# Rescheduling of the per-head step slots in the gated delta-net phase, with the q, k and output norm multiplies split into slots of their own

A Trainium2 kernel in raw Bass, reviewed for correctness before it was run.

## The reference

~~~python
import jax, jax.numpy as jnp
from jax import lax
import numpy as np
D_MODEL = 1024
BATCH = 1
SEQ = 1024
DEPTH = 2
D_PLE = 256
N_MIXERS = 2
GDN_HEADS = 8
GDN_DK = 128
GDN_DV = 128
GDN_CONV = 4
GDN_CHUNK = 64
GDN_QK = GDN_HEADS * GDN_DK
GDN_V = GDN_HEADS * GDN_DV
GDN_IN = 2 * GDN_QK + 2 * GDN_V + 2 * GDN_HEADS
FOX_HEADS = 16
FOX_DH = 64
FOX_BLOCK = 128
FOX_W = FOX_HEADS * FOX_DH
FOX_IN = 4 * FOX_W + FOX_HEADS
N_GDN = (DEPTH + 1) // 2
N_FOX = DEPTH // 2
DN_ALPHA = (2 * DEPTH) ** 0.25
DN_BETA = (8 * DEPTH) ** -0.25
LN_EPS = 1e-5
RMS_EPS = 1e-6
kernel_name = 'hybrid_gdn_fox_deepnorm_ple'
F32 = jnp.float32
def layer_norm(x, g, b):
    xf = x.astype(F32)
    mu = jnp.mean(xf, -1, keepdims=True)
    var = jnp.mean(jnp.square(xf - mu), -1, keepdims=True)
    return ((xf - mu) * lax.rsqrt(var + LN_EPS) * g + b).astype(x.dtype)
def rms_norm(x, g):
    xf = x.astype(F32)
    return (xf * lax.rsqrt(jnp.mean(xf * xf, -1, keepdims=True) + RMS_EPS) * g).astype(x.dtype)
def l2_normalize(x):
    xf = x.astype(F32)
    return xf * lax.rsqrt(jnp.sum(xf * xf, -1, keepdims=True) + RMS_EPS)
def causal_depthwise_conv(x, w):
    K, C = w.shape
    return lax.conv_general_dilated(x, w[:, None, :].astype(x.dtype), window_strides=(1,),
                                    padding=[(K - 1, 0)], dimension_numbers=('NWC', 'WIO', 'NWC'),
                                    feature_group_count=C)
def gated_delta_rule(q, k, v, beta, g):
    B, S, H, dk = q.shape
    dv = v.shape[-1]
    C = GDN_CHUNK
    N = S // C
    def to_chunks(t):
        return t.astype(F32).reshape(B, N, C, H, *t.shape[3:]).swapaxes(2, 3)
    q = to_chunks(q) * (dk ** -0.5)
    k = to_chunks(k)
    v = to_chunks(v)
    beta = to_chunks(beta)
    g = jnp.cumsum(to_chunks(g), axis=-1)
    causal = jnp.tril(jnp.ones((C, C), bool))
    strict = jnp.tril(jnp.ones((C, C), bool), -1)
    decay = jnp.exp(jnp.where(causal, g[..., :, None] - g[..., None, :], -jnp.inf))
    kb = k * beta[..., None]
    L = jnp.where(strict, jnp.einsum('bnhid,bnhjd->bnhij', kb, k) * decay, 0.0)
    eye = jnp.eye(C, dtype=F32)
    rhs = jnp.concatenate([v * beta[..., None], kb * jnp.exp(g)[..., None]], axis=-1)
    sol = lax.linalg.triangular_solve(eye + L, rhs, left_side=True, lower=True, unit_diagonal=True)
    u, w = sol[..., :dv], sol[..., dv:]
    a_qk = jnp.where(causal, jnp.einsum('bnhid,bnhjd->bnhij', q, k) * decay, 0.0)
    q_dec = q * jnp.exp(g)[..., None]
    k_dec = k * jnp.exp(g[..., -1:] - g)[..., None]
    g_last = jnp.exp(g[..., -1])
    def step(state, xs):
        q_c, k_c, u_c, w_c, a_c, gl = xs
        v_new = u_c - jnp.einsum('bhcd,bhde->bhce', w_c, state)
        o_c = jnp.einsum('bhcd,bhde->bhce', q_c, state) + jnp.einsum('bhij,bhje->bhie', a_c, v_new)
        state = state * gl[..., None, None] + jnp.einsum('bhcd,bhce->bhde', k_c, v_new)
        return state, o_c
    xs = tuple(jnp.moveaxis(t, 1, 0) for t in (q_dec, k_dec, u, w, a_qk, g_last))
    s0 = jnp.zeros((B, H, dk, dv), F32)
    _, o = lax.scan(step, s0, xs)
    return o.transpose(1, 0, 3, 2, 4).reshape(B, S, H, dv)
def gdn_mixer(x, w_in, conv_w, a_log, dt_bias, norm_g, w_out):
    B, S, _ = x.shape
    h = x @ w_in
    qkv, z, b_raw, a_raw = jnp.split(h, [2 * GDN_QK + GDN_V, 2 * GDN_QK + 2 * GDN_V,
                                         2 * GDN_QK + 2 * GDN_V + GDN_HEADS], axis=-1)
    qkv = jax.nn.silu(causal_depthwise_conv(qkv, conv_w))
    q, k, v = jnp.split(qkv, [GDN_QK, 2 * GDN_QK], axis=-1)
    q = l2_normalize(q.reshape(B, S, GDN_HEADS, GDN_DK))
    k = l2_normalize(k.reshape(B, S, GDN_HEADS, GDN_DK))
    v = v.reshape(B, S, GDN_HEADS, GDN_DV)
    beta = jax.nn.sigmoid(b_raw.astype(F32))
    g = -jnp.exp(a_log.astype(F32)) * jax.nn.softplus(a_raw.astype(F32) + dt_bias.astype(F32))
    o = gated_delta_rule(q, k, v, beta, g)
    o = rms_norm(o, norm_g) * jax.nn.silu(z.reshape(B, S, GDN_HEADS, GDN_DV).astype(F32))
    return o.reshape(B, S, GDN_V).astype(x.dtype) @ w_out
def forgetting_attention(q, k, v, c):
    B, S, H, Dh = q.shape
    nb = S // FOX_BLOCK
    kf = k.astype(F32)
    vf = v.astype(F32)
    c_t = c.transpose(0, 2, 1)
    q_blocks = (q.astype(F32) * (Dh ** -0.5)).reshape(B, nb, FOX_BLOCK, H, Dh).transpose(1, 0, 3, 2, 4)
    c_blocks = c_t.reshape(B, H, nb, FOX_BLOCK).transpose(2, 0, 1, 3)
    key_pos = jnp.arange(S)
    def one_block(args):
        qb, cb, blk = args
        logits = jnp.einsum('bhtd,bshd->bhts', qb, kf) + cb[..., None] - c_t[:, :, None, :]
        q_pos = blk * FOX_BLOCK + jnp.arange(FOX_BLOCK)
        logits = jnp.where(key_pos[None, :] <= q_pos[:, None], logits, -jnp.inf)
        probs = jax.nn.softmax(logits, axis=-1)
        return jnp.einsum('bhts,bshd->bthd', probs, vf)
    o = lax.map(one_block, (q_blocks, c_blocks, jnp.arange(nb)))
    return o.transpose(1, 0, 2, 3, 4).reshape(B, S, H, Dh)
def fox_mixer(x, w_in, b_f, q_norm_g, k_norm_g, w_out):
    B, S, _ = x.shape
    h = x @ w_in
    q, k, v, z, f_raw = jnp.split(h, [FOX_W, 2 * FOX_W, 3 * FOX_W, 4 * FOX_W], axis=-1)
    q = rms_norm(q.reshape(B, S, FOX_HEADS, FOX_DH), q_norm_g)
    k = rms_norm(k.reshape(B, S, FOX_HEADS, FOX_DH), k_norm_g)
    v = v.reshape(B, S, FOX_HEADS, FOX_DH)
    log_f = jax.nn.log_sigmoid(f_raw.astype(F32) + b_f.astype(F32))
    c = jnp.cumsum(log_f, axis=1)
    o = forgetting_attention(q, k, v, c)
    o = o * jax.nn.silu(z.reshape(B, S, FOX_HEADS, FOX_DH).astype(F32))
    return o.reshape(B, S, FOX_W).astype(x.dtype) @ w_out
def setup_inputs(seed: int = 0) -> dict:
    key = jax.random.key(seed)
    ks = jax.random.split(key, 20)
    nrm = jax.random.normal
    x = nrm(ks[0], (BATCH, SEQ, D_MODEL), F32)
    p = nrm(ks[1], (DEPTH, BATCH, SEQ, D_PLE), F32)
    ln_g = 1.0 + 0.02 * nrm(ks[2], (DEPTH, D_MODEL), F32)
    ln_b = 0.02 * nrm(ks[3], (DEPTH, D_MODEL), F32)
    ple_w_gate = nrm(ks[4], (DEPTH, D_MODEL, D_MODEL), F32) * D_MODEL ** -0.5
    ple_w_proj = nrm(ks[5], (DEPTH, D_PLE, D_MODEL), F32) * D_PLE ** -0.5
    gdn_w_in = nrm(ks[6], (N_GDN, D_MODEL, GDN_IN), F32) * D_MODEL ** -0.5
    gdn_conv_w = nrm(ks[7], (N_GDN, GDN_CONV, 2 * GDN_QK + GDN_V), F32) * GDN_CONV ** -0.5
    gdn_a_log = jnp.log(jax.random.uniform(ks[8], (N_GDN, GDN_HEADS), F32, 1.0, 16.0))
    dt = jnp.exp(jax.random.uniform(ks[9], (N_GDN, GDN_HEADS), F32, np.log(1e-3), np.log(1e-1)))
    gdn_dt_bias = dt + jnp.log(-jnp.expm1(-dt))
    gdn_norm_g = 1.0 + 0.02 * nrm(ks[10], (N_GDN, GDN_DV), F32)
    gdn_w_out = nrm(ks[11], (N_GDN, GDN_V, D_MODEL), F32) * (GDN_V ** -0.5) * DN_BETA
    fox_w_in = nrm(ks[12], (N_FOX, D_MODEL, FOX_IN), F32) * D_MODEL ** -0.5
    fox_b_f = jax.random.uniform(ks[13], (N_FOX, FOX_HEADS), F32, 1.0, 5.0)
    fox_q_norm_g = 1.0 + 0.02 * nrm(ks[14], (N_FOX, FOX_DH), F32)
    fox_k_norm_g = 1.0 + 0.02 * nrm(ks[15], (N_FOX, FOX_DH), F32)
    fox_w_out = nrm(ks[16], (N_FOX, FOX_W, D_MODEL), F32) * (FOX_W ** -0.5) * DN_BETA
    return {'x': x, 'p': p, 'ln_g': ln_g, 'ln_b': ln_b, 'ple_w_gate': ple_w_gate,
            'ple_w_proj': ple_w_proj, 'gdn_w_in': gdn_w_in, 'gdn_conv_w': gdn_conv_w,
            'gdn_a_log': gdn_a_log, 'gdn_dt_bias': gdn_dt_bias, 'gdn_norm_g': gdn_norm_g,
            'gdn_w_out': gdn_w_out, 'fox_w_in': fox_w_in, 'fox_b_f': fox_b_f,
            'fox_q_norm_g': fox_q_norm_g, 'fox_k_norm_g': fox_k_norm_g, 'fox_w_out': fox_w_out}
def reference(x, p, ln_g, ln_b, ple_w_gate, ple_w_proj, gdn_w_in, gdn_conv_w, gdn_a_log,
              gdn_dt_bias, gdn_norm_g, gdn_w_out, fox_w_in, fox_b_f, fox_q_norm_g,
              fox_k_norm_g, fox_w_out):
    for i in range(DEPTH):
        j = i // N_MIXERS
        if i % N_MIXERS == 0:
            y = gdn_mixer(x, gdn_w_in[j], gdn_conv_w[j], gdn_a_log[j], gdn_dt_bias[j],
                          gdn_norm_g[j], gdn_w_out[j])
        else:
            y = fox_mixer(x, fox_w_in[j], fox_b_f[j], fox_q_norm_g[j], fox_k_norm_g[j],
                          fox_w_out[j])
        x = layer_norm(DN_ALPHA * x + y, ln_g[i], ln_b[i])
        gate = jax.nn.sigmoid((x @ ple_w_gate[i]).astype(F32))
        x = x + (gate * (p[i] @ ple_w_proj[i]).astype(F32)).astype(x.dtype)
    return x
_drawn_inputs = setup_inputs
def setup_inputs(seed=0):
    import zlib
    import numpy as np
    out = dict(_drawn_inputs(seed))
    spreads = {}
    factors = {'gdn_norm_g': 8.0, 'fox_q_norm_g': 8.0, 'fox_k_norm_g': 8.0}
    for name, (base, spread) in spreads.items():
        noise = np.random.default_rng([zlib.crc32(name.encode()), seed]).standard_normal(out[name].shape)
        drawn = base * np.exp(spread * noise) if base else spread * noise
        out[name] = __import__('jax').numpy.asarray(drawn.astype(out[name].dtype))
    for name, factor in factors.items():
        out[name] = (out[name] * factor).astype(out[name].dtype)
    return out
~~~

## The kernel before

This version passed the check below.

Parts that the change does not touch are left out, as marked.

~~~python
import numpy as np
from contextlib import ExitStack
import concourse.bass as bass
from concourse import mybir
F32 = mybir.dt.float32
F32R = mybir.dt.float32r
ALU = mybir.AluOpType
ACT = mybir.ActivationFunctionType
P = 128
D = 1024
T = 1024
KT = D // P
NT = T // P
HALF = 512
H = 8
DK = 128
TAPS = 4
BIG = 1e30
RMS_EPS = 1e-6
LN_EPS = 1e-5
ALPHA = float((2 * 2) ** 0.25)
LEVELS = 6
class Phase(ExitStack):
# ... lines 24 to 27 left out
    def sb(self, name, shape, dtype=F32):
        return self.enter_context(self.nc.sbuf_tensor(f"{self.name}_{name}", shape, dtype))
    def ps(self, name, shape):
        return self.enter_context(self.nc.psum_tensor(f"{self.name}_{name}", shape, F32))
    def sem(self, name):
        self.semaphores.append(self.nc.alloc_semaphore(f"{self.name}_{name}"))
# ... lines 34 to 164 left out
                src = turned[half][:].rearrange("p (j t) -> p j t", j=4)
                step(act.activation(xh[:, 4 * half:4 * half + 4, t * P:(t + 1) * P], src, ACT.Copy), high_made)
                if n == 4:
                    act.wait_ge(small_loaded, 48)
                    step(act.activation(ab_hi[:], ab_raw[:], ACT.Copy), gate_high)
            for half in range(2):
                ts = slice(half * HALF, (half + 1) * HALF)
                act.wait_ge(ab_product, half + 1)
                step(act.activation(ab_sb[:, ts], ab_rows[:, ts], ACT.Copy), ab_copied)
            act.wait_ge(ab_made, 1)
            step(act.activation(work[0][:], ab[:, :, 0:H], ACT.Exp, scale=-1.0), exp_beta)
            act.wait_ge(decays_made, 1)
            step(act.activation(work[2][:], work[1][:], ACT.Exp))
            step(act.activation(a_log[:], a_log[:], ACT.Exp), exp_alpha)
            act.wait_ge(g_copied, 2)
            step(act.activation(gates["neg_beta_eg"][:], gates["g"][:], ACT.Exp))
            step(act.activation(gates["k_decay"][:], work[0][:], ACT.Exp))
            step(act.activation(gates["last"][:], totals[:, 0:NT * H].rearrange("p (c h) -> p c h", h=H), ACT.Exp))
            act.wait_ge(g_turned, 1)
            step(act.activation(g_rows[:], rows[0:NT * H, 0:P], ACT.Copy), rows_made)
            step(act.activation(work[4][:], work[0][:], ACT.Copy), e_made)
        @block.vector
        def _(dve):
            step = Step(dve, dve_step)
            for n in range(2 * NT):
                t, half = n // 2, n % 2
                dve.wait_ge(high_made, n + 1)
                src = turned[half][:].rearrange("p (j t) -> p j t", j=4)
                where = (slice(None), slice(4 * half, 4 * half + 4), slice(t * P, (t + 1) * P))
                step(dve.tensor_tensor(xl[where], src, xh[where].bitcast(F32), ALU.subtract), low_made)
                if n == 5:
                    dve.wait_ge(gate_high, 1)
                    step(dve.tensor_tensor(ab_lo[:], ab_raw[:], ab_hi[:].bitcast(F32), ALU.subtract), gate_low)
            bias = dt_bias[:].unsqueeze(1).to_broadcast([P, NT, H])
            dve.wait_ge(exp_beta, 1)
            step(dve.tensor_scalar(work[0][:], work[0][:], 1.0, None, ALU.add))
            step(dve.reciprocal(gates["beta"][:], work[0][:]))
            step(dve.tensor_tensor(work[3][:], ab[:, :, H:2 * H], bias, ALU.add))
            step(dve.scalar_tensor_tensor(work[1][:], work[3][:], -1.0, work[3][:], ALU.mult, ALU.min), decays_made)
            dve.wait_ge(exp_alpha, 1)
            log_one_plus(dve, step, work[2], work[1], work[4], work[0])
            step(dve.scalar_tensor_tensor(work[0][:], work[3][:], 0.0, work[1][:], ALU.max, ALU.add))
            step(dve.scalar_tensor_tensor(work[5][:], work[0][:], -1.0,
                                          a_log[:].unsqueeze(1).to_broadcast([P, NT, H]),
                                          ALU.mult, ALU.mult), g_made)
            dve.wait_ge(g_summed, 1)
            summed = cums[:, 0:NT * H].rearrange("p (c h) -> p c h", h=H)
            total = totals[:, 0:NT * H].rearrange("p (c h) -> p c h", h=H)
            step(dve.tensor_copy(gates["g"][:], summed), g_copied)
            step(dve.tensor_tensor(work[0][:], total, gates["g"][:], ALU.subtract), g_copied)
            dve.wait_ge(e_made, 1)
            step(dve.scalar_tensor_tensor(gates["neg_beta_eg"][:], gates["neg_beta_eg"][:], -1.0,
                                          gates["beta"][:], ALU.mult, ALU.mult))
def log_one_plus(dve, step, y, out, z2, series):
    step(dve.tensor_scalar(z2[:], y[:], 2.0, None, ALU.add))
    step(dve.reciprocal(out[:], z2[:]))
    step(dve.tensor_tensor(y[:], y[:], out[:], ALU.mult))
    step(dve.tensor_tensor(z2[:], y[:], y[:], ALU.mult))
    step(dve.tensor_scalar(series[:], z2[:], 2.0 / 17, None, ALU.mult))
    for odd in (15, 13, 11, 9, 7, 5, 3):
        step(dve.scalar_tensor_tensor(series[:], series[:], 2.0 / odd, z2[:], ALU.add, ALU.mult))
    step(dve.scalar_tensor_tensor(out[:], series[:], 2.0, y[:], ALU.add, ALU.mult))
STEPS = 8 * KT
AT_KK = 1
AT_QK = 2
AT_FIRST = 5
AT_KEYS = 6
AT_VALUES = 7
AT_LEVELS = 10
AT_CHUNKS = 28
AT_O_TAKE = 40
AT_SILU = 42
AT_Q_SUMS = 45
AT_K_SQUARES = 48
AT_K_SUMS = 50
AT_O_SQUARES = 52
AT_DECAYS = 54
AT_O_SUMS = 55
AT_EXP = 57
AT_EG = 60
def delta_net(nc, c, xh, xl, gates, w_in, conv_w, norm_g, g_rows_dram, qkvz_space, o_t):
    with Phase(nc, "gdn") as ph:
        sb, ps, sem = ph.sb, ph.ps, ph.sem
        w_raw = sb("w_raw", [P, 2, KT, P])
        w_hi = sb("w_hi", [P, 2, KT, P], F32R)
        w_lo = sb("w_lo", [P, 2, KT, P], F32R)
        raw = sb("raw", [P, 2, TAPS - 1 + T])
        qkvz = qkvz_space[:].rearrange("p (b n) t -> p b n t", b=2)
        g_rows = sb("g_bc", [P, T])
        lower = sb("lower", [P, T])
        inv = sb("inv", [P, T])
        inv_t = sb("inv_t", [P, T])
        att_t = sb("att_t", [P, T])
        y = sb("y", [P, 2, T // 4])
        k_rows = sb("k_rows", [P, T])
        v_rows = sb("v_rows", [P, T])
        eg = sb("eg", [P, T])
        squares = sb("squares", [P, T])
        rest = sb("rest", [P, P])
        v_new = sb("v_new", [P, P])
        state = sb("state", [P, 2, P])
        taps = sb("taps", [P, TAPS, 3 * H])
        gain = sb("gain", [P, 1])
        eps = sb("gdn_eps", [P, 1])
        unit = [ps(f"unit{n}", [P, HALF]) for n in range(2)]
        w0, w1, w2 = ps("w0", [P, T]), ps("w1", [P, T]), ps("w2", [P, T])
        w_loaded = [sem(f"w_loaded{n}") for n in range(2)]
        g_loaded = sem("g_loaded")
        small = sem("taps_loaded")
        pool_step, act_step, dve_step = sem("gdn_pool_step"), sem("gdn_act_step"), sem("gdn_dve_step")
        w_high, w_low = sem("w_high"), sem("w_low")
        unit_made, unit_taken, conv_made = sem("unit_made"), sem("unit_taken"), sem("conv_made")
        z_ready, v_ready, squared = sem("z_ready"), sem("v_ready"), sem("squared")
        v_turned, bv_made = sem("v_turned"), sem("bv_made")
        o_squared, o_summed, o_rms, o_done = sem("o_squared"), sem("o_summed"), sem("o_rms"), sem("o_done")
        summed, norms, normed = sem("summed"), sem("norms"), sem("normed")
        exponents, decays, eg_made = sem("exponents"), sem("decays"), sem("eg_made")
        k_turned, kd_made = sem("k_turned"), sem("kd_made")
        kk_made, qk_made, att_made = sem("kk_made"), sem("qk_made"), sem("att_made")
        q_decayed, inv2_made, inv2_turned, inv2_copied = sem("q_decayed"), sem("inv2_made"), sem("inv2_turned"), sem("inv2_copied")
        y_product, y_made, x_product, x_made = sem("y_product"), sem("y_made"), sem("x_product"), sem("x_made")
        t_turned, t_copied = sem("t_turned"), sem("t_copied")
        ks_made, rest_made, tr_made, vn_made = sem("ks_made"), sem("rest_made"), sem("tr_made"), sem("vn_made")
        ds_made, s_made, o_made, o_taken = sem("ds_made"), sem("s_made"), sem("o_made"), sem("o_taken")
        block = ph.enter_context(nc.Block())
        def columns(j):
            head, kind = j // 4, j % 4
            return slice(kind * H * DK + head * DK, kind * H * DK + (head + 1) * DK)
        def chunk(n):
            return slice(n * P, (n + 1) * P)
        @block.sync
        def _(sp):
            def load(j):
                if j >= 2:
                    sp.wait_ge(w_low, j - 1)
                sp.dma_start(w_raw[:, j % 2], w_in[:, columns(j)].rearrange("(k p) n -> p k n", p=P)
                             ).then_inc(w_loaded[j % 2], 16)
            load(0)
            with nc.allow_non_contiguous_dma(reason="the taps of a channel on its partition"):
                for tap in range(TAPS):
                    sp.dma_start(taps[:, tap], conv_w[tap].rearrange("(b p) -> p b", p=P)).then_inc(small, 16)
                sp.dma_start(gain[:], norm_g.rearrange("(p n) -> p n", n=1)).then_inc(small, 16)
            load(1)
            for it in range(H + 1):
                if it < H:
# ... lines 310 to 321 left out
            def low_part(j):
                pool.wait_ge(w_high, j + 1)
                step(pool.tensor_tensor(w_lo[:, j % 2], w_raw[:, j % 2], w_hi[:, j % 2].bitcast(F32),
                                        ALU.subtract), w_low)
            low_part(0)
            for it in range(H + 1):
                p = it - 1
                for s in range(STEPS):
                    if it < H and s % 16 == 4 and 4 * it + s // 16 + 1 < 4 * H:
                        low_part(4 * it + s // 16 + 1)
                    if 0 <= p < H and s == AT_QK:
                        pool.wait_ge(qk_made, p + 1)
                        pool.wait_ge(eg_made, p + 1)
                        q = qkvz[:, p % 2, 0]
                        step(pool.tensor_tensor(q, q, eg[:], ALU.mult), q_decayed)
        @block.tensor
        def _(pe):
            def project(it, s):
                u, k = s // KT, s % KT
                n, j, half = 8 * it + u, 4 * it + u // 2, u % 2
                if k == 0:
                    pe.wait_ge(w_low, j + 1)
                    if n >= 2:
                        pe.wait_ge(unit_taken, n - 1)
                out, ts = unit[n % 2][:], slice(half * HALF, (half + 1) * HALF)
                pe.matmul(out, w_hi[:, j % 2, k, :], xh[:, k, ts], start=(k == 0), stop=False)
                pe.matmul(out, w_hi[:, j % 2, k, :], xl[:, k, ts], start=False, stop=False)
                mm = pe.matmul(out, w_lo[:, j % 2, k, :], xh[:, k, ts], start=False, stop=(k == KT - 1))
                if k == KT - 1:
                    mm.then_inc(unit_made, 1)
            def column_sums(outs, src, signal):
                for half, out in enumerate(outs):
                    ts = slice(half * HALF, (half + 1) * HALF)
                    mm = pe.matmul(out, c["ones"][:], src[:, ts], start=True, stop=True)
                mm.then_inc(signal, 1)
            def turn(out, src, signal, chunks):
                for n in chunks:
                    mm = pe.transpose(out[:, chunk(n)], src[:, chunk(n)], c["ident"][:])
                mm.then_inc(signal, 1)
            def head_work(p, s):
                q, k, v = (qkvz[:, p % 2, n] for n in range(3))
                if s == AT_KK:
                    pe.wait_ge(normed, 2 * p + 2)
                    if p:
                        pe.wait_ge(s_made, 9 * p)
                    for n in range(NT):
                        mm = pe.matmul(w2[:, chunk(n)], k[:, chunk(n)], k[:, chunk(n)], start=True, stop=True)
                    mm.then_inc(kk_made, 1)
                if s == AT_QK:
                    for n in range(NT):
                        mm = pe.matmul(w1[:, chunk(n)], k[:, chunk(n)], q[:, chunk(n)], start=True, stop=True)
                    mm.then_inc(qk_made, 1)
                if s == AT_FIRST:
                    for g in range(2):
                        pe.wait_ge(inv2_made, 2 * p + g + 1)
                        turn(w2, inv, inv2_turned, range(4 * g, 4 * g + 4))
                if s == AT_KEYS:
                    if p:
                        pe.wait_ge(o_rms, p)
                    turn(w0, k, k_turned, range(NT))
                if s == AT_VALUES:
                    pe.wait_ge(v_ready, p + 1)
                    pe.wait_ge(att_made, p + 1)
                    turn(w1, v, v_turned, range(NT))
                if s == AT_O_SUMS:
                    pe.wait_ge(o_squared, p + 1)
                    column_sums((w0[:, 0:HALF], w0[:, HALF:T]), eg, o_summed)
                level, what = (s - AT_LEVELS) // 3, (s - AT_LEVELS) % 3
                if 0 <= level < LEVELS:
                    for g in range(2):
                        if what == 0:
                            if level == 0:
                                pe.wait_ge(inv2_copied, 2 * p + g + 1)
                            else:
                                pe.wait_ge(x_made, 12 * p + 2 * level - 1 + g)
                            for n in range(4):
                                mm = pe.matmul(as_blocks(w2[:, g * HALF + 64 * n:g * HALF + 64 * n + 64], level),
                                               lower[:, chunk(4 * g + n)],
                                               right_halves(inv_t[:, chunk(4 * g + n)], level), start=True, stop=True)
                            mm.then_inc(y_product, 1)
                        if what == 1:
                            pe.wait_ge(y_made, 12 * p + 2 * level + g + 1)
                            if level == 0:
                                pe.wait_ge(bv_made, p + 1)
                            else:
                                pe.wait_ge(t_copied, 10 * p + 2 * level - 1 + g)
                            for n in range(4):
                                mm = pe.matmul(w1[:, g * HALF + 64 * n:g * HALF + 64 * n + 64],
                                               inv[:, chunk(4 * g + n)], y[:, g, 64 * n:64 * n + 64],
                                               start=True, stop=True)
                            mm.then_inc(x_product, 1)
                        if what == 2 and level < LEVELS - 1:
                            pe.wait_ge(x_made, 12 * p + 2 * level + g + 1)
                            if level == 0:
                                pe.wait_ge(kd_made, p + 1)
                            turn(w0, inv_t, t_turned, range(4 * g, 4 * g + 4))
                n, what = (s - AT_CHUNKS) // 3, (s - AT_CHUNKS) % 3
                if 0 <= n < NT and s >= AT_CHUNKS:
                    if what == 0:
                        pe.wait_ge(s_made, 9 * p + n + 1)
                        pe.wait_ge(q_decayed, p + 1)
                        pe.matmul(w2[:, 0:P], k[:, chunk(n)], state[:, n % 2], start=True, stop=True).then_inc(ks_made, 1)
                        pe.matmul(w0[:, chunk(n)], state[:, n % 2], q[:, chunk(n)], start=True, stop=False)
                    if what == 1:
                        pe.wait_ge(x_made, 12 * p + 12)
                        pe.wait_ge(rest_made, NT * p + n + 1)
                        pe.matmul(w2[:, HALF:HALF + P], inv_t[:, chunk(n)], rest[:], start=True, stop=True
                                  ).then_inc(tr_made, 1)
                    if what == 2:
                        pe.wait_ge(vn_made, NT * p + n + 1)
                        pe.matmul(w1[:, 0:P], k_rows[:, chunk(n)], v_new[:], start=True, stop=True).then_inc(ds_made, 1)
                        pe.matmul(w0[:, chunk(n)], v_new[:], att_t[:, chunk(n)], start=False, stop=True
                                  ).then_inc(o_made, 1)
            for it in range(H + 1):
                for s in range(STEPS):
                    if it < H:
                        project(it, s)
                    if it >= 1:
                        head_work(it - 1, s)
                    if it < H and s in (AT_Q_SUMS, AT_K_SUMS):
                        kind = int(s == AT_K_SUMS)
                        pe.wait_ge(squared, 2 * it + kind + 1)
                        if kind:
                            pe.wait_ge(norms, 2 * it + 1)
                        elif it:
                            pe.wait_ge(o_taken, 2 * it - 1)
                        column_sums((w1[:, HALF:T], w0[:, 0:HALF]), squares, summed)
        @block.scalar
        def _(act):
            step = Step(act, act_step)
            def high_part(j):
# ... lines 453 to 475 left out
            def own_work(h, s):
                q, k = qkvz[:, h % 2, 0], qkvz[:, h % 2, 1]
                if s == AT_SILU:
# ... lines 479 to 483 left out
                    step(act.activation(squares[:], q, ACT.Square), squared)
                if s == AT_K_SQUARES:
                    act.wait_ge(normed, 2 * h + 1)
                    step(act.activation(squares[:], k, ACT.Square), squared)
                if s in (AT_Q_SUMS, AT_K_SUMS):
                    act.wait_ge(summed, 2 * h + int(s == AT_K_SUMS) + 1)
                    root(squares, (w1[:, HALF:T], w0[:, 0:HALF]), norms, 1.0)
                if s == AT_EXP:
                    act.wait_ge(exponents, 2 * h + 1)
                    step(act.activation(lower[:], lower[:], ACT.Exp, scale=-1.0), decays)
                    act.wait_ge(exponents, 2 * h + 2)
                    step(act.activation(att_t[:], att_t[:], ACT.Exp), decays)
                if s == AT_EG:
                    if h:
                        act.wait_ge(o_done, h)
# ... lines 499 to 501 left out
            for it in range(H + 1):
                p = it - 1
                for s in range(STEPS):
                    if it < H and s % 16 == 4 and 4 * it + s // 16 + 1 < 4 * H:
                        high_part(4 * it + s // 16 + 1)
                    if it < H and s % 8 == 0 and s:
                        take_unit(it, s // 8 - 1)
                    if it < H:
                        own_work(it, s)
                    if p < 0:
                        continue
                    if s == AT_O_SUMS:
                        act.wait_ge(o_summed, p + 1)
                        root(eg, (w0[:, 0:HALF], w0[:, HALF:T]), o_rms, 1.0 / DK)
                    if s == AT_KEYS:
                        act.wait_ge(k_turned, p + 1)
                        for n in range(NT):
                            step(act.activation(k_rows[:, chunk(n)], w0[:, chunk(n)], ACT.Copy,
                                                scale=gates["k_decay"][:, n, p:p + 1]),
                                 kd_made if n == NT - 1 else None)
                    if s == AT_FIRST:
                        for g in range(2):
                            act.wait_ge(inv2_turned, 2 * p + g + 1)
                            step(act.activation(inv_t[:, g * HALF:(g + 1) * HALF], w2[:, g * HALF:(g + 1) * HALF],
                                                ACT.Copy), inv2_copied)
                    level, what = (s - AT_LEVELS) // 3, (s - AT_LEVELS) % 3
                    if 0 <= level < LEVELS - 1 and what == 2:
                        for g in range(2):
                            act.wait_ge(t_turned, 10 * p + 2 * level + g + 1)
                            step(act.activation(inv[:, g * HALF:(g + 1) * HALF], w0[:, g * HALF:(g + 1) * HALF],
                                                ACT.Copy), t_copied)
                    if s == AT_O_TAKE:
                        act.wait_ge(o_made, NT * p + NT // 2)
                        step(act.activation(o_t[:, p, 0:HALF], w0[:, 0:HALF], ACT.Copy), o_taken)
                    if s == AT_O_SQUARES:
                        act.wait_ge(o_made, NT * p + NT)
                        step(act.activation(o_t[:, p, HALF:T], w0[:, HALF:T], ACT.Copy), o_taken)
                        step(act.activation(eg[:], o_t[:, p], ACT.Square), o_squared)
                if it < H:
                    take_unit(it, 7)
                    v, z = qkvz[:, it % 2, 2], qkvz[:, it % 2, 3]
                    act.wait_ge(conv_made, 6 * it + 6)
                    step(act.activation(v, v, ACT.Silu), v_ready)
                    step(act.activation(z, z, ACT.Silu), z_ready)
        @block.vector
        def _(dve):
            step = Step(dve, dve_step)
            step(dve.memset(raw[:, :, 0:TAPS - 1], 0.0))
            step(dve.memset(eps[:], RMS_EPS))
            dve.wait_ge(small, 16 * (TAPS + 1))
            def convolve(it, u, part):
                kind, half = u // 2, u % 2
                if part == 0:
                    dve.wait_ge(unit_taken, 8 * it + u + 1)
                src = raw[:, (3 * it + kind) % 2]
                out = qkvz[:, it % 2, kind, half * HALF:(half + 1) * HALF]
                tap = TAPS - 1 - part
                shifted = src[:, half * HALF + tap:half * HALF + tap + HALF]
                weight = taps[:, tap, kind * H + it:kind * H + it + 1]
                if part == 0:
                    step(dve.tensor_scalar(out, shifted, weight, None, ALU.mult))
                else:
                    step(dve.scalar_tensor_tensor(out, shifted, weight, out, ALU.mult, ALU.add),
                         conv_made if part == TAPS - 1 else None)
            def own_work(h, s):
                q, k = qkvz[:, h % 2, 0], qkvz[:, h % 2, 1]
                if s == AT_Q_SUMS:
                    dve.wait_ge(norms, 2 * h + 1)
                    step(dve.scalar_tensor_tensor(q, q, DK ** -0.5, squares[:], ALU.mult, ALU.mult), normed)
                if s == AT_K_SUMS:
                    dve.wait_ge(norms, 2 * h + 2)
                    step(dve.tensor_tensor(k, k, squares[:], ALU.mult), normed)
                if s == AT_DECAYS:
                    dve.wait_ge(g_loaded, 16 * (h + 1))
                    for n in range(NT):
                        step(dve.scalar_tensor_tensor(lower[:, chunk(n)], g_rows[:, chunk(n)],
                                                      gates["g"][:, n, h:h + 1], c["above_big"][:],
                                                      ALU.subtract, ALU.max), exponents if n == NT - 1 else None)
                    if h:
                        dve.wait_ge(o_made, NT * h)
                    for n in range(NT):
                        step(dve.scalar_tensor_tensor(att_t[:, chunk(n)], g_rows[:, chunk(n)],
                                                      gates["g"][:, n, h:h + 1], c["below_neg"][:],
                                                      ALU.subtract, ALU.min), exponents if n == NT - 1 else None)
            def head_work(p, s):
                if s == AT_KK:
                    dve.wait_ge(kk_made, p + 1)
                    dve.wait_ge(decays, 2 * p + 1)
                    for g in range(2):
                        for n in range(4 * g, 4 * g + 4):
                            step(dve.scalar_tensor_tensor(lower[:, chunk(n)], w2[:, chunk(n)],
                                                          gates["beta"][:, n, p:p + 1], lower[:, chunk(n)],
                                                          ALU.mult, ALU.mult))
                        four = slice(g * HALF, (g + 1) * HALF)
                        view = lambda ap: ap[:, four].rearrange("p (n t) -> p n t", n=4)
                        step(dve.tensor_tensor(view(inv), view(lower), c["odd_below"][:].unsqueeze(1).to_broadcast(
                            [P, 4, P]), ALU.mult))
                        step(dve.tensor_tensor(view(inv), view(inv), c["ident"][:].unsqueeze(1).to_broadcast(
                            [P, 4, P]), ALU.add), inv2_made)
                if s == AT_VALUES:
                    dve.wait_ge(v_turned, p + 1)
                    for n in range(NT):
                        step(dve.tensor_scalar(v_rows[:, chunk(n)], w1[:, chunk(n)], gates["beta"][:, n, p:p + 1], None,
                                               ALU.mult), bv_made if n == NT - 1 else None)
                    step(dve.memset(state[:, 0], 0.0), s_made)
                if s == AT_O_SUMS:
                    dve.wait_ge(o_rms, p + 1)
                    dve.wait_ge(z_ready, p + 1)
                    step(dve.scalar_tensor_tensor(o_t[:, p], o_t[:, p], gain[:, 0:1], eg[:], ALU.mult, ALU.mult))
                    step(dve.tensor_tensor(o_t[:, p], o_t[:, p], qkvz[:, p % 2, 3], ALU.mult), o_done)
                if s == AT_QK:
                    dve.wait_ge(qk_made, p + 1)
                    dve.wait_ge(decays, 2 * p + 2)
                    step(dve.tensor_tensor(att_t[:, 0:HALF], w1[:, 0:HALF], att_t[:, 0:HALF], ALU.mult))
                    step(dve.tensor_tensor(att_t[:, HALF:T], w1[:, HALF:T], att_t[:, HALF:T], ALU.mult), att_made)
                level, what = (s - AT_LEVELS) // 3, (s - AT_LEVELS) % 3
                if 0 <= level < LEVELS:
                    for g in range(2):
                        four = slice(g * HALF, g * HALF + 256)
                        if what == 0:
                            dve.wait_ge(y_product, 12 * p + 2 * level + g + 1)
                            mask = c["level_mask"][:, level].unsqueeze(1).to_broadcast([P, 4, P // 2])
                            step(dve.tensor_tensor(y[:, g].rearrange("p (n t) -> p n t", n=4),
                                                   w2[:, four].rearrange("p (n t) -> p n t", n=4), mask, ALU.mult),
                                 y_made)
                        if what == 1:
                            dve.wait_ge(x_product, 12 * p + 2 * level + g + 1)
                            x = right_halves(inv_t[:, g * HALF:(g + 1) * HALF], level)
                            step(dve.tensor_tensor(x, x, as_blocks(w1[:, four], level), ALU.add), x_made)
                n, what = (s - AT_CHUNKS) // 3, (s - AT_CHUNKS) % 3
                if 0 <= n < NT and s >= AT_CHUNKS:
                    if what == 0:
                        dve.wait_ge(ks_made, NT * p + n + 1)
                        step(dve.scalar_tensor_tensor(rest[:], w2[:, 0:P], gates["neg_beta_eg"][:, n, p:p + 1],
                                                      v_rows[:, chunk(n)], ALU.mult, ALU.add), rest_made)
                    if what == 1:
                        dve.wait_ge(tr_made, NT * p + n + 1)
                        step(dve.tensor_copy(v_new[:], w2[:, HALF:HALF + P]), vn_made)
                    if what == 2:
                        dve.wait_ge(ds_made, NT * p + n + 1)
                        step(dve.scalar_tensor_tensor(state[:, (n + 1) % 2], state[:, n % 2],
                                                      gates["last"][:, n, p:p + 1], w1[:, 0:P], ALU.mult, ALU.add),
                             s_made)
            for it in range(H + 1):
                for s in range(STEPS):
                    if it < H:
                        own_work(it, s)
                    if it >= 1:
                        head_work(it - 1, s)
                    u, part = s // 8 - 1, (s % 8 - 1) // 2
                    if it < H and 0 <= u < 6 and s % 2 == 1:
                        convolve(it, u, part)
def mixer_out(nc, c, o, turned, residual, w_out, ln_g, ln_b, w_hi, w_lo, x1, name):
    with Phase(nc, name) as ph:
        sb, ps, sem = ph.sb, ph.ps, ph.sem
        RAW = 3
        w_raw = sb("w_raw", [P, RAW, D])
        o_hi, o_lo = sb("o_hi", [P, 2, KT, P], F32R), sb("o_lo", [P, 2, KT, P], F32R)
        old = sb("old", [P, 2, D])
        mixed = sb("mixed", [P, 2, D])
        gain, shift = sb("gain", [P, D]), sb("shift", [P, D])
        stats, moments = sb("stats", [P, 2, 2, 6]), sb("moments", [P, 2, 2])
        rstd, eps = sb("rstd", [P, 2]), sb("eps", [P, 1])
        out = [ps(f"y{n}", [P, D]) for n in range(3)]
        flip = [ps(f"flip{n}", [P, HALF]) for n in range(2)]
        w_loaded = [sem(f"w_loaded{n}") for n in range(RAW)]
        x_loaded = [sem(f"x_loaded{n}") for n in range(2)]
        ln_loaded = sem("ln_loaded")
        act_step, dve_step, pool_step = sem("act_step"), sem("dve_step"), sem("pool_step")
        w_high, w_low, o_high, o_low = sem("w_high"), sem("w_low"), sem("o_high"), sem("o_low")
        flipped, y_made, mixed_made = sem("flipped"), sem("y_made"), sem("mixed_made")
# ... lines 673 to 799 left out
def gated_embedding(nc, c, x1, p_emb, w_gate, w_proj, out_dram, xh, xl, stored, name):
    KP = p_emb.shape[1] // P
    with Phase(nc, name) as ph:
        sb, ps, sem = ph.sb, ph.ps, ph.sem
        RAW, KW = 2, KP + KT
# ... lines 805 to 1027 left out
FH = 16
DH = 64
PAIRS = FH // 2
WIDTH = FH * DH
def fox_values(nc, c, xh, xl, w_in, b_f, c_rows, values, gate_z):
    with Phase(nc, "fv") as ph:
        sb, ps, sem = ph.sb, ph.ps, ph.sem
        RAW, PANELS = 3, 4
# ... lines 1036 to 1052 left out
        F = NT * FH
# ... lines 1054 to 1184 left out
F_STEPS = 32
AT_SUMS = 1
AT_ITEMS = 7
ITEMS = 2 * NT
LAG_TURN, LAG_OUT = 2, 3
# ... lines 1190 to 1449 left out
def build_program(nc, a, out):
    g_rows = nc.dram_tensor("g_rows_scratch", (NT * H, P), F32, kind="Internal").ap()
    c_rows = nc.dram_tensor("c_rows_scratch", (NT * FH, P), F32, kind="Internal").ap()
    x2 = nc.dram_tensor("x2_scratch", (T, D), F32, kind="Internal").ap()
    with ExitStack() as ctx:
        x2_stored = ctx.enter_context(nc.semaphore("x2_stored"))
        output_stored = ctx.enter_context(nc.semaphore("output_stored"))
        sb = lambda n, s, d=F32: ctx.enter_context(nc.sbuf_tensor(n, s, d))
# ... lines 1458 to 1460 left out
        with ExitStack() as gdn:
            sb1 = lambda n, s, d=F32: gdn.enter_context(nc.sbuf_tensor(n, s, d))
            o_t = sb1("o_t", [P, H, T])
            with ExitStack() as masks:
                sb2 = lambda n, s, d=F32: masks.enter_context(nc.sbuf_tensor(n, s, d))
# ... lines 1466 to 1479 left out
        with ExitStack() as fox:
            gate_z = fox.enter_context(nc.sbuf_tensor("gate_z", [P, NT, WIDTH], F32))
# ... lines 1482 to 1489 left out
_INS = ["x", "p", "ln_g", "ln_b", "ple_w_gate", "ple_w_proj", "gdn_w_in", "gdn_conv_w", "gdn_a_log", "gdn_dt_bias",
        "gdn_norm_g", "gdn_w_out", "fox_w_in", "fox_b_f", "fox_q_norm_g", "fox_k_norm_g", "fox_w_out"]
def kernel(**inputs):
# ... lines 1493 to 1498 left out
    for name in _INS:
        a = _np.ascontiguousarray(inputs[name])
        arrays[f"in_{name}_dram"] = a
        args[name] = nc.dram_tensor(f"in_{name}_dram", a.shape, _mybir.dt.from_np(a.dtype), kind="ExternalInput").ap()
    out = nc.dram_tensor("out_0_dram", (1, T, D), F32, kind="ExternalOutput").ap()
# ... lines 1504 to 1507 left out
~~~

## The change

The change spreads the cross-engine hand-offs of each head further apart in the 64-step schedule, so that an engine reaches a wait after its producer has had time to finish. The key transposes move ahead of the first inverse transposes. VectorE's norm multiplies for q, k and the output move a few steps behind the roots on ScalarE that feed them. Because the key sums now fall after the output squares, TensorE takes one extra wait before it reuses the `w0` banks for the output sums.

~~~diff
--- before.py
+++ after.py
@@ -226,23 +226,26 @@
     step(dve.scalar_tensor_tensor(out[:], series[:], 2.0, y[:], ALU.add, ALU.mult))
 STEPS = 8 * KT
 AT_KK = 1
 AT_QK = 2
-AT_FIRST = 5
-AT_KEYS = 6
-AT_VALUES = 7
+AT_KEYS = 3
+AT_FIRST = 7
+AT_VALUES = 8
 AT_LEVELS = 10
 AT_CHUNKS = 28
 AT_O_TAKE = 40
 AT_SILU = 42
 AT_Q_SUMS = 45
-AT_K_SQUARES = 48
-AT_K_SUMS = 50
+AT_Q_NORM = 49
+AT_K_SQUARES = 50
 AT_O_SQUARES = 52
+AT_K_SUMS = 53
 AT_DECAYS = 54
 AT_O_SUMS = 55
-AT_EXP = 57
-AT_EG = 60
+AT_K_NORM = 57
+AT_EXP = 58
+AT_O_NORM = 59
+AT_EG = 61
 def delta_net(nc, c, xh, xl, gates, w_in, conv_w, norm_g, g_rows_dram, qkvz_space, o_t):
     with Phase(nc, "gdn") as ph:
         sb, ps, sem = ph.sb, ph.ps, ph.sem
         w_raw = sb("w_raw", [P, 2, KT, P])
@@ -383,8 +386,10 @@
                     pe.wait_ge(v_ready, p + 1)
                     pe.wait_ge(att_made, p + 1)
                     turn(w1, v, v_turned, range(NT))
                 if s == AT_O_SUMS:
+                    if p + 1 < H:
+                        pe.wait_ge(norms, 2 * p + 4)
                     pe.wait_ge(o_squared, p + 1)
                     column_sums((w0[:, 0:HALF], w0[:, HALF:T]), eg, o_summed)
                 level, what = (s - AT_LEVELS) // 3, (s - AT_LEVELS) % 3
                 if 0 <= level < LEVELS:
@@ -564,12 +569,12 @@
                     step(dve.scalar_tensor_tensor(out, shifted, weight, out, ALU.mult, ALU.add),
                          conv_made if part == TAPS - 1 else None)
             def own_work(h, s):
                 q, k = qkvz[:, h % 2, 0], qkvz[:, h % 2, 1]
-                if s == AT_Q_SUMS:
+                if s == AT_Q_NORM:
                     dve.wait_ge(norms, 2 * h + 1)
                     step(dve.scalar_tensor_tensor(q, q, DK ** -0.5, squares[:], ALU.mult, ALU.mult), normed)
-                if s == AT_K_SUMS:
+                if s == AT_K_NORM:
                     dve.wait_ge(norms, 2 * h + 2)
                     step(dve.tensor_tensor(k, k, squares[:], ALU.mult), normed)
                 if s == AT_DECAYS:
                     dve.wait_ge(g_loaded, 16 * (h + 1))
@@ -603,9 +608,9 @@
                     for n in range(NT):
                         step(dve.tensor_scalar(v_rows[:, chunk(n)], w1[:, chunk(n)], gates["beta"][:, n, p:p + 1], None,
                                                ALU.mult), bv_made if n == NT - 1 else None)
                     step(dve.memset(state[:, 0], 0.0), s_made)
-                if s == AT_O_SUMS:
+                if s == AT_O_NORM:
                     dve.wait_ge(o_rms, p + 1)
                     dve.wait_ge(z_ready, p + 1)
                     step(dve.scalar_tensor_tensor(o_t[:, p], o_t[:, p], gain[:, 0:1], eg[:], ALU.mult, ALU.mult))
                     step(dve.tensor_tensor(o_t[:, p], o_t[:, p], qkvz[:, p % 2, 3], ALU.mult), o_done)
~~~

## The check

The check is the build for the chip, then a run in the instruction-level simulator with its race detector on. The run must end, and the outputs must be finite and agree with the reference within bounds. The ways it can end:

A. it passes
B. a data race: two accesses to the same memory (SBUF, PSUM or DRAM) that nothing orders, a PSUM bank conflict among them
C. a semaphore race: a wait that different increments can meet, or an increment or clear that is not ordered with a wait and can change what the wait sees
D. deadlock or hang: instructions wait on each other for ever, whether the build finds the cycle, the simulator stops, or the run times out
E. NaN or inf turns up in an output or on the way
F. wrong values: finite, but they differ from the reference by more than the check allows
G. a read of memory that was never written or still holds another tile's data, or an access out of bounds
H. the build refuses the kernel: no space, an operand or instruction that the hardware rules do not allow, or a check of the builder such as low-precision accumulation
I. the chip stops the program with an error

## The review, before the run

The engines walk the same `(it, s)` grid, so the change can break two things: orderings that used to follow from program order, and the absence of wait cycles. With `p = it - 1`, each moved item is traced below.

**`w0` around the sums (least trusted place).**
- The K sums write `w1[:, HALF:T]` and `w0[:, 0:HALF]` at s=53. ScalarE's `root` reads them at s=53.
- The O squares now come first, at s=52, so `o_squared` no longer implies that the K root has read `w0`.
- The O sums at s=55 overwrite both `w0` banks. The new `pe.wait_ge(norms, 2 * p + 4)` covers this. `norms` rises twice per head, so 2p+4 = 2·it+2 is the K root of head `it`.
- At `it = H` no K sums run, and the guard `p + 1 < H` skips the wait. At `it = 1` the wait is 4, which head 1 reaches.
- The upper `w0` bank is copied out before `o_squared`, on the same in-order engine.

**Key transposes at s=3.**
- `turn(w0, k, …)` follows `o_rms >= p`, so the last root read of `w0` is over.
- For p=0 the s=1 wait `normed >= 2` implies that both roots of head 0 are done. It also orders the write of `k`.
- The next `w0` write, at s=12, waits on `kd_made`.
- `k_rows` was last read by TensorE at s=51 of the previous trip, and ScalarE passed `o_made` at s=52.

**`w2` and `w1`.**
- KK at s=1 waits `s_made >= 9p`, matching one memset and eight updates per head.
- The inverse transposes at s=7 wait on `inv2_made`, bank by bank. The level-0 write waits on `inv2_copied`.
- QK writes `w1` at s=2, after `normed` (K root read) and `s_made` (chunk read).
- Values at s=8 wait on `att_made`. Level 0 waits on `bv_made`.

**Accumulation groups in `w0`.** Each chunk opens at what=0 and closes at what=2. The Q sums at s=45 clear only the lower bank, whose chunks 0–3 closed by s=39 and were copied at s=40 (`o_taken >= 2*it - 1`). The K sums at s=53 come after every group has closed.

**`squares`.** The order is q² (42), Q sums (45), Q root (45), Q norm (49), k² (50, waits `normed >= 2h+1`), K sums (53), K root (53), K norm (57). Each overwrite follows a wait on its last reader. The next q² is in the following trip, after VectorE's convolutions. The exact wait there is in lines left out, but that work follows K norm in VectorE's order.

**`eg`.** O squares (52), O sums (55), root (55), O norm (59), then the Exp at s=61 behind `o_done >= h`. GpSimd's read at s=2 precedes `q_decayed`, the chunk matmuls and `o_made`.

**z slot.** O norm reads parity p%2, and that parity is first rewritten in trip it+1 at s=56. ScalarE has already passed `o_done` at s=61 of this trip.

**Decays.** VectorE writes `lower` and then, after `o_made >= NT*h` (TensorE s=51), `att_t` at s=54. The exponentials at s=58 wait on `exponents`. K norm now follows the decays on VectorE, and the two share no buffer.

**Deadlock.** Each wait in the visible schedule points to an earlier slot or to an earlier item of the same slot:
- ScalarE 50 needs VectorE 49, which needs ScalarE 45, which needs TensorE 45.
- TensorE 53 needs ScalarE 50. TensorE 55 needs ScalarE 52 and 53.
- VectorE 57 needs ScalarE 53. VectorE 59 needs ScalarE 55. ScalarE 61 needs VectorE 59.
- `take_unit` at s=48 and s=56 needs projections that end at s=47 and s=55, issued before that step's head work.
- Trip 0 has no head work, and trip H has no own work. Both close.

**Semaphores.** No increment was added or dropped. `norms`, `summed`, `squared` and `normed` each keep one incrementing engine.

**Numerics and space.** The arithmetic, shapes and allocations are unchanged.

What remains open is in the omitted bodies of `root`, `take_unit` and the sync loads. They are untouched, and the one-increment-per-call reading of `norms` matches the old waits.

A 0.93, B 0.03, C 0.005, D 0.015, E 0.003, F 0.01, G 0.003, H 0.002, I 0.002.

Forecast: A.

## The result

The version passed the check.

## An earlier try

An earlier version of this change failed with a data race:

~~~text
PsumBankConflict: PSUM bank conflict (core 0): Activation READ(gdn_w0) and the earlier PE WRITE(gdn_w0) both use PSUM bank 2, partitions 0-31, and nothing orders them: the earlier instruction is PE instruction #708 and engine Activation is only synchronized with PE instructions through #701. Two engines may not access one 2048-byte PSUM bank within the same 32-partition quadrant at the same time, reads included and whether or not their bytes overlap (here partitions 0-127 on PE and 0-127 on Activation): the bank is one single-ported RAM per partition and the hardware does not arbitrate. On trn2 the NEFF runs to completion and NRT reports TRAINIUM_NC_ERROR_TYPE_PSUM_COLLISION (NRT_EXEC_COMPLETED_WITH_ERR, code 1004), a colliding read can return corrupted data and a colliding Activation or DVE write is mostly dropped; measured for every pairing of a PE write, an Activation read or write and a DVE read or write in one block, clean across quadrants and across banks. Order the two with a semaphore wait, or put them on different banks. (neuron-cc's scheduler fences such pairs, in a pass concourse does not run; Tile serializes the accesses to each PSUM bank.)
[cut]
~~~

From that version to this one:

~~~diff
--- before.py
+++ after.py
@@ -381,18 +381,20 @@
                 if s == AT_KEYS:
                     if p:
                         pe.wait_ge(o_rms, p)
                     turn(w0, k, k_turned, range(NT))
                 if s == AT_VALUES:
                     pe.wait_ge(v_ready, p + 1)
                     pe.wait_ge(att_made, p + 1)
                     turn(w1, v, v_turned, range(NT))
                 if s == AT_O_SUMS:
+                    if p + 1 < H:
+                        pe.wait_ge(norms, 2 * p + 4)
                     pe.wait_ge(o_squared, p + 1)
                     column_sums((w0[:, 0:HALF], w0[:, HALF:T]), eg, o_summed)
                 level, what = (s - AT_LEVELS) // 3, (s - AT_LEVELS) % 3
                 if 0 <= level < LEVELS:
                     for g in range(2):
                         if what == 0:
                             if level == 0:
                                 pe.wait_ge(inv2_copied, 2 * p + g + 1)
                             else:
~~~

## Which parts matter

Each of these was run through the same check:

- the change without its part at lines 230 to 232 (from `AT_FIRST = 5`) of the kernel before: passed the check
- the change without its part at lines 387 to 387 (from `pe.wait_ge(o_squared, p + 1)`) of the kernel before: failed with a data race ("PsumBankConflict: PSUM bank conflict (core 0): Activation READ(gdn_w0) and the earlier PE WRITE(gdn_w0) both use PSUM bank 2, partitions 0-31, and nothing orders them: the earlier instruction is PE instruction #708 and engine Activation is only synchronized with PE instructions through #701. Two engines may not access one 2048-byte PSUM bank within the same 32-partition quadrant at the same time, reads included and whether or not their bytes overlap (here partitions 0-127 on PE and 0-127 on Activation): the bank is one single-ported RAM per partition and")

## Why

The version passed. The deciding place is the reuse of `w0` for the output sums, and the runs show this directly.

**`w0` between the K sums and the O sums.**
- Before the change, the K sums stood at s=50 and the O squares at s=52. ScalarE reads the K sums in `root`, then squares the output. Its in-order stream made `o_squared` imply that the K root had read `w0`.
- Now `AT_O_SQUARES = 52` comes before `AT_K_SUMS = 53`, so `pe.wait_ge(o_squared, p + 1)` no longer says anything about the K root.
- Without the new wait, TensorE could issue `column_sums((w0[:, 0:HALF], w0[:, HALF:T]), eg, o_summed)` at s=55 while ScalarE was still reading `w0[:, 0:HALF]`.

The earlier try lacked the new wait and failed with `Activation READ(gdn_w0)` against `PE WRITE(gdn_w0)` on bank 2. Leaving that part out of the final change gave the same message again.

The instruction numbers fit. After the last K-sum matmul come three projection matmuls at s=54 and three at s=55, then the first O-sum matmul. That is seven later, as #708 is to #701 if waits are not counted. By the same count the trip is `it = 1`: 584 matmuls and transposes of this phase precede the first O-sum matmul there, and the earlier phases add the rest. In the next trip 998 precede it, which is already more than #708 allows.

**The value of the wait.** `norms` rises twice per head: Q root, then K root. With p = it − 1, 2p + 4 = 2·it + 2, which is the K root of head `it`. A target of 2p + 3 would be met by the Q root at s=45 and would leave the race (not run).

**The guard.** In the last trip p = 7, so the target would be 18. Eight heads give only 16 increments. Without `if p + 1 < H` TensorE would wait for ever there (not run). No K sums run in that trip, so skipping the wait is sound.

**No cycle through the new wait.** TensorE waits at s=55 for ScalarE's K root at s=53. That root needs `summed` from TensorE at s=53, which is earlier in TensorE's own order. ScalarE's O squares at s=52 need `o_made` from TensorE at s=51.

**`squares`.** VectorE's Q norm moved from s=45 to s=49, so it reads the Q root later. ScalarE's overwrite at s=50 stays behind `act.wait_ge(normed, 2 * h + 1)`, which the Q norm raises. The K norm at s=57 reads the K root, and TensorE's next use of `k` waits on `pe.wait_ge(normed, 2 * p + 2)`.

**`eg`.** The O norm moved to s=59. ScalarE's refill at s=61 stays behind `act.wait_ge(o_done, h)`, and `o_done` is raised by the last multiply of the O norm.

**Key transposes at s=3.** `turn(w0, k, k_turned, range(NT))` follows `pe.wait_ge(o_rms, p)`, so the last O root has finished with `w0`. The next writer of `w0`, at s=12, waits on `kd_made`. The version that keeps the old slots 5, 6 and 7 also passed. So these three constants neither carry the pass nor endanger it.

**Not settled.** The moves of Q norm, K norm and O norm were not run one at a time. The bodies of `root` and `take_unit` and part of the sync block are left out, so one `norms` increment per root is read from the waits on it. Whether the new slots save time is not shown.

## On a chip

The pass covers ordering and values in the simulator; no run on a chip is shown, so neither the timing nor the chip's results are settled. The Trainium skill's "PSUM — Partial Sum Buffer" page says that the hardware does not arbitrate a bank collision but returns an error status and often wrong data, so the `norms` wait matters there as well.

## The review in hindsight

The review was right, and its least-trusted place is the one the runs single out. The deciding step was: "The O squares now come first, at s=52, so `o_squared` no longer implies that the K root has read `w0`." It then checked that the new wait covers the gap: "2p+4 = 2·it+2 is the K root of head `it`."

That found an ordering that had held through ScalarE's program order, and matched the added line to it by number. The earlier try and the run without that line both failed at this access pair. Its finding that the key transposes are safe at s=3 agrees with the final pass, and the old slots pass too.

It stated openly that it inferred one increment per `root` call from the old waits, since that body is left out. No real flaw appears in the argument about `w0`.

## What to carry to other kernels

When a change reorders work on one engine, look for semaphores that were trusted for more than the instruction that raises them. Where a later item's signal stood as proof that an earlier item was done through stream order alone, that proof is gone once the two change places. For a wait added to restore the order, work out which increment meets the target, and check the last trip, where the producer may not run at all. Treat a PSUM read by one engine against a write by another in the same bank and quadrant as needing its own proof of order.
